# A change to a kernel

A Trainium2 kernel in Tile. Each change is traced through the code before it is run; then its result is given, and at the end why.

## The inputs

From the reference program:

~~~python
D_MODEL = 1024
BATCH = 1
SEQ = 256
DEPTH = 1
CHUNK = 64
Q_BLOCK = 128
EPS = 1e-6
NEG_INF = -1e30
N_ATTN_HEADS = 8
HEAD_DIM = D_MODEL // (2 * N_ATTN_HEADS)
V_HEAD_DIM = 2 * HEAD_DIM
QK_WIDTH = N_ATTN_HEADS * 2 * HEAD_DIM
ATTN_WIDTH = N_ATTN_HEADS * V_HEAD_DIM
D_RNN = (5 * D_MODEL) // 4
RNN_BLOCK = 64
N_RNN_BLOCKS = D_RNN // RNN_BLOCK
CONV_WIDTH = 4
RG_C = 8.0
N_BRANCH = 2
IN_SPLITS = (QK_WIDTH, 2 * QK_WIDTH, 2 * QK_WIDTH + ATTN_WIDTH,
             2 * QK_WIDTH + ATTN_WIDTH + D_RNN, 2 * QK_WIDTH + ATTN_WIDTH + 2 * D_RNN)
IN_COLS = 2 * QK_WIDTH + ATTN_WIDTH + 2 * D_RNN + N_BRANCH * D_MODEL
PEER_HEADS = 8
PEER_N_KEYS = 128
PEER_N_EXPERTS = PEER_N_KEYS ** 2
PEER_QDIM = 256
PEER_HALF = PEER_QDIM // 2
PEER_TOPK = 16
PEER_BLOCK = 128
N_HEADS = 8
HEAD_DIM_2 = 64
ATTN_WIDTH_2 = N_HEADS * HEAD_DIM_2
CONV_WIDTH_2 = D_MODEL // 2
CONV_KERNEL = 31
N_EXPERTS = 32
TOP_K = 4
D_EXPERT = D_MODEL
SWIGLU_LIMIT = 7.0
SWIGLU_ALPHA = 1.702
N_MOD = 6
def setup_inputs(seed=0):
    out = dict(first_inputs(seed))
    for name, value in second_inputs(seed + 1).items():
        if name != "x":
            out[name + "_2"] = value
    return out
def setup_inputs(seed=0):
    import zlib
    import numpy as np
    out = dict(_drawn_inputs(seed))
    spreads = {}
    factors = {'b_gate': 4.122,
     'q_norm_g': 2.845,
     'lambda_k2': 5.844,
     'b_rg_a': 7.416,
     'b_rg_x': 6.939,
     'b_ada_2': 2.706,
     'norm1_g_2': 7.014,
     'conv_b_2': 23.303,
     'conv_ln_g_2': 7.241,
     'conv_ln_b_2': 36.44,
     'b_router_2': 24.138,
     'b_exp_in_2': 27.671,
     'b_exp_out_2': 34.357,
     'norm2_g_2': 3.971}
    for name, (base, spread) in spreads.items():
        noise = np.random.default_rng([zlib.crc32(name.encode()), seed]).standard_normal(out[name].shape)
        drawn = base * np.exp(spread * noise) if base else spread * noise
        out[name] = jnp.asarray(drawn.astype(out[name].dtype))
    for name, factor in factors.items():
        out[name] = (out[name] * factor).astype(out[name].dtype)
    return out
~~~

## The kernel

This version passes the check below. Parts that the changes do not touch are left out, as marked.

~~~python
import heapq
import itertools
import math
from collections import deque
from contextlib import ExitStack
import concourse.bass as bass
import concourse.tile as tile
from concourse import mybir
from concourse._compat import with_exitstack
F32 = mybir.dt.float32
F32R = mybir.dt.float32r
U32 = mybir.dt.uint32
# ... lines 13 to 15 left out
OP = mybir.AluOpType
AX = mybir.AxisListType
PSUM = bass.MemoryType.PSUM
D = 1024
S = 256
NEG = -1e30
_COLS = [
# ... lines 23 to 33 left out
NCOLS = _n
MIX = (0.5, 1.5, 2, 2)
class Background:
# ... lines 37 to 40 left out
    def add(self, gen, delay=0.0):
        heapq.heappush(self.heap, (self.now + delay, self.n, gen))
        self.n += 1
    def step(self, us):
        self.now += us
        while self.heap and self.heap[0][0] <= self.now:
            _, n, gen = heapq.heappop(self.heap)
# ... lines 48 to 50 left out
    def drain(self):
        while self.heap:
            self.step(max(0.0, self.heap[0][0] - self.now))
# ... lines 54 to 63 left out
    def add(self, srcs, halves=2):
        self.todo.extend((s, halves) for s in srcs)
# ... lines 66 to 103 left out
def tile_kernel(ctx, tc, a, out, tap=None):
    nc = tc.nc
    tap = tap or (lambda name, t: None)
    ctx.enter_context(tc.manual_schedule())
    V, ACT, PE, GP = nc.vector, nc.scalar, nc.tensor, nc.gpsimd
    def pool(stack, name, bufs=1, space=None, side=None):
        kw = {}
        if space is not None:
            kw["space"] = space
        if side is not None:
            kw["side"] = side
        return stack.enter_context(tc.tile_pool(name=name, bufs=bufs, reuse_waits="tile", **kw))
    bg = Background()
    def products(ps, trios, start, stop):
        for n, (l, r) in enumerate(trios):
            PE.matmul(ps, l, r, start=start and n == 0, stop=stop and n == len(trios) - 1, skip_group_check=True)
        bg.step((0.107 if trios[0][1].shape[-1] <= 256 else 0.213) * len(trios))
    def by_channels(ps, w, act, start, stop, parts="hl"):
        (wh, wl), (ah, al) = w, act
        products(ps, [(wh, ah), (wh, al)] * ("h" in parts) + [(wl, ah)] * ("l" in parts), start, stop)
    def by_tokens(ps, act, w, start, stop, parts="hl"):
        (wh, wl), (ah, al) = w, act
        products(ps, [(ah, wh), (al, wh)] * ("h" in parts) + [(ah, wl)] * ("l" in parts), start, stop)
    def mm(ps, lhsT, rhs, start=True, stop=True):
        PE.matmul(ps, lhsT, rhs, start=start, stop=stop, skip_group_check=True)
    def kslice(kt):
        return slice(kt // 2 * 256 + kt % 2, kt // 2 * 256 + 256, 2)
    const = pool(ctx, "const")
    cols = const.tile([128, NCOLS], F32, name="cols")
    nc.scalar.dma_start(out=cols, in_=a["cols"])
    def col(name, i=0, n=1):
        o, w = _OFF[name]
        return cols[:, o + i:o + i + n]
    X = const.tile([128, 2, D], F32, name="X")
    for tt in range(2):
        nc.sync.dma_start(out=X[:, tt], in_=a["x"][tt * 128:(tt + 1) * 128])
    iota = const.tile([128, 128], F32, name="iota")
    GP.iota(iota, pattern=[[1, 128]], base=0, channel_multiplier=0, allow_small_or_imprecise_dtypes=True)
    diff = const.tile([128, 128], F32, name="diff")
    GP.iota(diff, pattern=[[1, 128]], base=0, channel_multiplier=-1, allow_small_or_imprecise_dtypes=True)
    ident = const.tile([128, 128], F32, name="ident")
    V.tensor_scalar(ident, diff, 0.0, None, op0=OP.is_equal)
    ones = const.tile([128, 128], F32, name="ones")
    V.memset(ones, 1.0)
    scr = const.tile([128, 2, 128], F32, name="scr")
    eps5 = const.tile([128, 1], F32, name="eps5")
# ... lines 150 to 155 stand in the diff
    stream.hip = pool(ws, "hi", 3)
    stream.lop = pool(ws, "lo", 2)
    w_in = a["w_in"]
    stream.add([w_in[cb, kh] for cb in range(15) for kh in range(2)])
    for nm, kt2 in (("w_br_attn", 4), ("w_br_rnn", 5), ("w_out", 4)):
        stream.add([a[nm][i] for i in range(kt2)])
    stream.add([a["w_peer_q"][cb, kh] for cb in range(4) for kh in range(2)])
    stream.add([a["peer_uT"][j] for j in range(64)])
    stream.add([a["peer_v"][j] for j in range(64)])
    for n in range(48):
        c = n // 16 * 2048 + n % 2 * 1024
        kt = n // 2 % 8
        stream.aside.append(a["w_ada_2"][kt * 128:(kt + 1) * 128, c:c + 1024])
# ... lines 169 to 173 left out
        stream.add([a[nm][i] for i in range(n2)])
    stream.load()
    def rsqrt(out, ms):
        GP.tensor_tensor(out=out, in0=ms, in1=nhalf.to_broadcast(list(ms.shape)), op=OP.pow)
    def power(pl, name, ms, n):
        r = pl.tile([128, n], F32, name=name)
        rsqrt(r, ms)
        return r
    def rms_rstd(src, pl, eps, junk):
        rs = []
        for tt in range(2):
            ss = pl.tile([128, 1], F32, name="ss")
            if tt:
                V.scalar_tensor_tensor(junk[1], src[:, 1], 1.0, src[:, 1], op0=OP.mult, op1=OP.mult, accum_out=ss)
            else:
                ACT.activation(junk[0], src[:, 0], AF.Square, accum_out=ss)
            V.tensor_scalar(ss, ss, 1.0 / D, eps, op0=OP.mult, op1=OP.add)
            rs.append(power(const, "rs%d" % tt, ss, 1))
            V.tensor_scalar(scr[:, tt], ident, rs[tt], None, op0=OP.mult)
        return rs
    def rotating(mem):
        n = {"ry": 0, "rj": 0}
        def tile(name):
            n[name] += 1
            o = 1024 * (name == "rj") + 512 * (n[name] % 2)
            return mem[:, o:o + 512]
        return tile
    def residual(banks, pl, eps, gain=None, scratch=None):
        scratch = scratch or (lambda n: pl.tile([128, 512], F32, name=n))
        rs = []
        ss = [pl.tile([128, 2], F32, name="ss2") for _ in range(2)]
        ys = list(banks)
        def mult(i):
            if gain is not None:
                ys[i] = scratch("ry")
                V.tensor_tensor(out=ys[i], in0=banks[i], in1=gain[:, i % 2 * 512:(i % 2 + 1) * 512], op=OP.mult)
        def add(i):
            x = X[:, i // 2, i % 2 * 512:(i % 2 + 1) * 512]
            V.tensor_tensor(out=x, in0=ys[i], in1=x, op=OP.add)
            ACT.activation(scratch("rj"), x, AF.Square, accum_out=ss[i // 2][:, i % 2:i % 2 + 1])
        def mean(tt):
            ms = pl.tile([128, 1], F32, name="ms")
            V.tensor_tensor(out=ms, in0=ss[tt][:, 0:1], in1=ss[tt][:, 1:2], op=OP.add)
            V.tensor_scalar(ms, ms, 1.0 / D, eps, op0=OP.mult, op1=OP.add)
            rs.append(power(const, "rs%d" % tt, ms, 1))
        def diag(tt):
            V.tensor_scalar(scr[:, tt], ident, rs[tt], None, op0=OP.mult)
        for f, n in ((mult, 0), (add, 0), (mult, 1), (add, 1), (mult, 2), (mean, 0), (add, 2), (mult, 3), (diag, 0),
                     (add, 3), (mean, 1), (diag, 1)):
            f(n)
        return rs
    def four_of(psS, psT, psO):
        s2 = psS.tile([128, 2, 512], F32, name="psS")
        return [s2[:, 0], s2[:, 1], psT.tile([128, 512], F32, name="psT"), psO.tile([128, 512], F32, name="psO")]
    def norm_T(src, tiles, put, rows=lambda kt: slice(kt * 128, (kt + 1) * 128)):
        ps = [p.tile([128, 512], F32, name=n) for p, n in tiles]
        for tt in range(2):
            for kt in range(8):
                mm(ps[kt % 4][:, kt // 4 * S + tt * 128:kt // 4 * S + (tt + 1) * 128], src[:, tt, rows(kt)], scr[:, tt],
                   kt < 4 and tt == 0, tt == 1)
            if tt == 0:
                stream.load()
                stream.ahead(1)
        for kt in range(8):
            put(kt, ps[kt % 4][:, kt // 4 * S:(kt // 4 + 1) * S])
            if kt == 1:
                stream.ahead(2, 2)
# ... lines 241 to 247 left out
    def wide_channels(banks, act, n):
        AH, AL = act
        for w, order in halves_of(n):
            for i, k, parts in order:
                hi, lo = w[k]
                for b in range(2):
                    c = slice((2 * i + b) * 128, (2 * i + b + 1) * 128)
                    by_channels(banks[i][:, b * S:(b + 1) * S], (hi[:, c], lo[:, c]), (AH[:, k], AL[:, k]),
                                k == 0 and b == 0, k == n - 1 and "l" in parts, parts)
    def tokens_product(banks, w, act, i, k, n, parts="hl"):
        tt, dh = divmod(i, 2)
# ... lines 259 to 269 stand in the diff
        stream.load()
        stream.ahead()
    def gated(ps, gate_):
        for i in range(4):
            m2 = gate_[:, 2 * i:2 * i + 2].rearrange("p b t -> p (b t)")
            V.tensor_tensor(out=m2, in0=ps[i], in1=m2, op=OP.mult)
            yield 1.2
    def mix(ps, gate_, other, mH, mL):
        n, m, H, L = [[t[:, 2 * i:2 * i + 2].rearrange("p b t -> p (b t)") for i in range(4)]
                      for t in (gate_, other, mH, mL)]
        def mult(i):
            V.tensor_tensor(out=n[i], in0=ps[i], in1=n[i], op=OP.mult)
            (GP if i else V).tensor_tensor(out=m[i], in0=m[i], in1=n[i], op=OP.add)
        def high(i):
            ACT.activation(H[i], m[i], AF.Copy)
# ... lines 285 to 302 left out
    def channels_half(ps, act, kg0, half, ktop):
        hi, lo = stream.next()
        AH, AL = act
        for b in range(4):
            for k in range(2):
                kg = kg0 + half * 2 + k
                c = slice(k * 512 + b * 128, k * 512 + (b + 1) * 128)
                by_channels(ps[b // 2][:, (b % 2) * S:(b % 2 + 1) * S], (hi[:, c], lo[:, c]), (AH[:, kg], AL[:, kg]),
                            kg == 0 and b % 2 == 0, kg == ktop)
    def tokens_half(ps, act, kg0, half, ktop):
        hi, lo = stream.next()
        AH, AL = act
        for k in range(2):
            kg = kg0 + half * 2 + k
            w = (hi[:, k * 512:(k + 1) * 512], lo[:, k * 512:(k + 1) * 512])
            for tt in range(2):
                t = slice(tt * 128, (tt + 1) * 128)
                by_tokens(ps[tt], (AH[:, kg, t], AL[:, kg, t]), w, kg == 0, kg == ktop)
    b1 = ExitStack()
    with b1:
        keep = pool(b1, "keep1")
        tmp = pool(b1, "tmp1", 2)
        small = pool(b1, "small1", 4)
        lin = pool(b1, "lin", 4, PSUM)
        psS = pool(b1, "psS", 1, PSUM)
        psT = pool(b1, "psT", 1, PSUM)
        psO = pool(b1, "psO", 1, PSUM)
        four = lambda: four_of(psS, psT, psO)
# ... lines 331 to 333 left out
        rs = rms_rstd(X, small, 1e-6, [qkv[:, 2, :D], qkv[:, 2, D:]])
# ... lines 335 to 348 left out
        GP.dma_start(out=lam, in_=a["lambdas"].partition_broadcast(128))
# ... lines 350 to 393 left out
        def qk_post(ps, which, hb4):
            qn, rr = [], []
            for tt in range(2):
                sq = tmp.tile([128, 512], F32, name="sq")
                ACT.activation(sq, ps[tt], AF.Square)
                ss = small.tile([128, 8], F32, name="qss")
                V.tensor_reduce(out=ss, in_=sq.rearrange("p (g d) -> p g d", d=64), axis=AX.X, op=OP.add)
                ms = small.tile([128, 8], F32, name="qms")
# ... lines 402 to 413 left out
            for tt in range(2):
# ... lines 415 to 417 left out
                ACT.activation(qT[which][:, hb4 * 4:(hb4 + 1) * 4, tt * 128:(tt + 1) * 128], pt, AF.Copy,
                               scale=col(("q_norm_g", "k_norm_g")[which]))
                yield 1.5
        def attention(h, tt):
# ... lines 422 to 433 left out
            for c in range(2):
                ACT.activation(e[:, c, :kl], ps[:, c, :kl], AF.Exp, scale=0.125, bias=m[:, c:c + 1],
                               accum_out=s[:, c:c + 1])
# ... lines 437 to 448 left out
            po = psO.tile([128, 512], F32, name="psO")
# ... lines 450 to 485 left out
            ps = [lin.tile([128, 512], F32, name="lin") for _ in range(2)]
# ... lines 487 to 496 left out
        sg = keep.tile([128, 16, S], F32, name="sg")
# ... lines 498 to 511 left out
                ps = psO.tile([128, 512], F32, name="psO")
# ... lines 513 to 519 left out
        def rnn_mid():
# ... lines 521 to 558 left out
            rHL.append((keep.tile([128, 10, S], F32R, name="Tt"), keep.tile([128, 10, S], F32R, name="At")))
# ... lines 560 to 567 left out
            ps = [lin.tile([128, 512], F32, name="lin") for _ in range(2)]
# ... lines 569 to 594 left out
        ps = [lin.tile([128, 512], F32, name="lin") for _ in range(4)]
        wide_channels(ps, rows[0], 8)
        bg.drain()
        tap("sg", sg)
        follow(gated(ps, sg[:, :8]))
        ps = four()
        wide_channels(ps, rHL[0], 10)
        mH = keep.tile([128, 8, S], F32R, name="hH")
        mL = keep.tile([128, 8, S], F32R, name="hL")
        follow(mix(ps, sg[:, 8:], sg[:, :8], mH, mL))
        ps = [lin.tile([128, 512], F32, name="lin") for _ in range(4)]
        wide_tokens(ps, (mH, mL), 8)
        rs = residual(ps, tmp, 1e-6, scratch=lambda n: tmp.tile([128, 512], F32, name="sq"))
    tap("xmid", X)
    b2 = ExitStack()
    with b2:
# ... lines 611 to 615 left out
        V.tensor_copy(out=iob, in_=iota[:, :, None].to_broadcast([128, 128, 4]))
# ... lines 617 to 621 left out
        lin = pool(us, "linu", 4, PSUM)
# ... lines 623 to 634 left out
        GP.dma_start(out=xd, in_=X)
        SK = qp.tile([128, 16, 128], F32, name="SK")
        GP.dma_start(out=SK, in_=a["sub_keysT"])
# ... lines 638 to 648 left out
        def routing(tt):
# ... lines 650 to 679 left out
            iF = rp.tile([128, 16, 16], F32, name="iF")
            V.tensor_copy(out=iF, in_=i16)
            pu = rp.tile([128, 2, 128], U32, name="pu")
# ... lines 683 to 698 left out
            for i in range(2):
                for hh in range(2):
                    r = slice(64 * hh, 64 * hh + 64)
                    eq = rp.tile([128, 64, 16], F32, name="eq")
# ... lines 703 to 721 left out
            ps = [lin.tile([128, 512], F32, name="lin") for _ in range(2)]
# ... lines 723 to 731 left out
            ps = lin.tile([128, 512], F32, name="lin")
# ... lines 733 to 757 left out
        def spread():
# ... lines 759 to 763 left out
            for t4 in range(S // 4):
# ... lines 765 to 777 left out
                if NA + j < 128:
                    ACT.activation(XB[:, j:, t], pj[:, NA + j:], AF.Copy)
# ... lines 780 to 791 left out
        ps = u_chunk()
        while scored[0] < 16:
            bg.step(0.5)
        qs.close()
        tap("sc", sc)
        xa = pool(b2, "xa")
        XA = xa.tile([128, NA, S], F32, name="XA")
# ... lines 799 to 802 left out
        bg.drain()
        tap("GT", GT)
# ... lines 805 to 808 left out
        gp_ = pool(gs, "gp", 2, side="right")
        slots.append([gp_.tile([128, 4, 128], F32, name=n, bufs=1) for n in ("Ag", "B")])
        def wsplit(j):
# ... lines 812 to 814 left out
            ACT.activation(wh, x_, AF.Copy)
# ... lines 816 to 818 left out
        bg.add(spread())
        for jp in range((128 - NA) // 2):
            ps = u_chunk()
            if 2 * jp + 2 == 128 - NA:
                bg.drain()
                gs.close()
                wp = pool(vs, "wp", 2)
                wx = {0: wsplit(0)}
            gelu(XB[:, 2 * jp:2 * jp + 2], ps)
        us.close()
        hbs.close()
        GP.dma_start(out=X, in_=xd)
# ... lines 831 to 845 stand in the diff
            i = 32 * ((v % 2) * 2 + half)
            return ident[:, i:i + 1], modr[:, v // 2]
        vp = pool(vs, "vp", 2, side="right")
        stream.wholep = pool(vs, "whole", 2)
        psV = pool(vs, "psV", 1, PSUM, side="right")
        acc = [[psV.tile([128, 512], F32, name="acc%d%d" % (tt, dh)) for dh in range(2)] for tt in range(2)]
        psC = pool(vs, "psC", 1, PSUM)
        psM = pool(vs, "psM", 1, PSUM)
        cs = vp.tile([128, 8], F32, name="cs", bufs=1)
        def silu_c():
            ACT.activation(cs, col("c_2", 0, 8), AF.Sigmoid)
            V.tensor_tensor(out=cs, in0=cs, in1=col("c_2", 0, 8), op=OP.mult)
            yield 0
        bg.add(silu_c(), 4)
        def mod_chunk(n):
            g, kt, h = n // 16, n // 2 % 8, n % 2
            acc_ = XA[:, 8 * g + 4 * h:8 * g + 4 * h + 4].rearrange("p j t -> p (j t)")
            raw, _ = stream.wholes.popleft()
# ... lines 864 to 867 left out
            if kt == 7 and h:
                bg.add(mod_rows(g), 2.5)
        def mod_rows(g):
            pm = psM.tile([128, 512], F32, name="psM")
            for q in range(4):
                part = XA[:, 8 * g + 2 * q:8 * g + 2 * q + 2].rearrange("p j t -> p (j t)")
                mm(pm[32 * q:32 * q + 32], ones[:, :32], part)
            yield 2.5
            V.tensor_tensor(out=modr[:, g], in0=pm, in1=modr[:, g], op=OP.add)
        def mod_columns():
            tap("modr", modr)
            pm_ = psC.tile([128, 3, 4, 4], F32, name="psC")
# ... lines 880 to 885 stand in the diff
            for j, gain in ((0, col("norm1_g_2", 0, 8)), (2, g2p.rearrange("p n j -> p (n j)"))):
                V.scalar_tensor_tensor(mc[:, j], mc[:, j], 1.0, gain, op0=OP.add, op1=OP.mult)
            yield 0
        def act(j, t):
            return [x_[:, t] for x_ in wx[j]]
        banks = [acc[tt][dh] for tt in range(2) for dh in range(2)]
        nmod = 0
        for w, order in halves_of(128):
            j = max(w)
            if j == 127:
                wx[127] = wsplit(127)
            else:
                wx = {j: wx[j], j + 1: wsplit(j + 1)}
            for i, k, parts in order:
                tokens_product(banks, w[k], act, i, k, 128, parts)
            if j >= 6:
                stream.load_aside()
            if stream.wholes and stream.age >= stream.wholes[0][1] + 3:
                mod_chunk(nmod)
                nmod += 1
                if nmod == 48:
                    bg.add(mod_columns(), 8)
        rs = residual(banks, vp, 1e-5, scratch=rotating(XA[:, 40:48].rearrange("p j t -> p (j t)")))
        vs.close()
    tap("x1", X)
    NE = 32
    C = 64
# ... lines 913 to 915 left out
    rings = [(pool(ctx, "ring1", RING1, side="right"), "w")] * RING1
# ... lines 917 to 927 left out
    def source(e, n, h, fixed):
        v, n = (w1v, n) if n < 4 else (w2v, n - 4)
        c = slice(0, 4 * D) if h is None else slice(2 * D * h, 2 * D * (h + 1))
        return v[e, n, :, c] if fixed else v[bass.ds(e, 1), n, :, c].rearrange("o p c -> p (o c)")
    def issue():
        p, n, h = chunks.popleft()
        if h is None:
            ring, name = rings[bigs[0] % (RING1 + RING2)]
            bigs[0] += 1
            w = ring.tile([128, 4 * D], F32, name=name)
        else:
            w = stream.rawp.tile([128, 2 * D], F32, name="raw")
# ... lines 940 to 944 left out
        issued.append((w, h))
# ... lines 946 to 949 left out
    def fetch(n):
        got = []
        while not got or got[-1][1] == 0:
            if not issued:
                issue()
            got.append(issued.popleft())
        w = 2 * D if n < 4 else D
        return [t[:, i:i + w] for t, _ in got for i in range(0, t.shape[-1], w)]
    def row(tiles, vec, dst):
        for half in range(2):
            i, r = mod_part(vec, half)
            p, name = tiles[half]
            pg = p.tile([128, 512], F32, name=name)
# ... lines 963 to 968 stand in the diff
        keep = pool(b3, "keep3")
        tmp = pool(b3, "tmp3", 2)
        small = pool(b3, "small3", 4)
        lin = pool(b3, "lin3", 4, PSUM)
        psS = pool(b3, "psS3", 1, PSUM)
        psT = pool(b3, "psT3", 1, PSUM)
        psO = pool(b3, "psO3", 1, PSUM)
        four = lambda: four_of(psS, psT, psO)
        hH = keep.tile([128, 8, S], F32R, name="hH")
        hL = keep.tile([128, 8, S], F32R, name="hL")
        sg = keep.tile([128, 16, S], F32, name="sg")
        def put3(kt, ps):
            ACT.activation(hH[:, kt], ps, AF.Identity, scale=mc[:, 0, kt:kt + 1], bias=mc[:, 1, kt:kt + 1])
            y = sg[:, kt % 4]
            V.tensor_scalar(y, ps, mc[:, 0, kt:kt + 1], mc[:, 1, kt:kt + 1], op0=OP.mult, op1=OP.add)
            (GP if kt > 1 else V).tensor_tensor(out=hL[:, kt], in0=y, in1=hH[:, kt].bitcast(F32), op=OP.subtract)
        norm_T(X, [(psT, "psT"), (psO, "psO"), (lin, "lin"), (lin, "lin")], put3)
        qk = keep.tile([128, 2, 4, S], F32, name="qk")
# ... lines 987 to 992 left out
        rowg = vt.rearrange("p a c -> p (a c)")
        z, e_, l_ = [sg[:, i] for i in range(3)]
        w_, F8 = sg[:, 12], sg[:, 13]
        nF8 = w_
        def setup2():
            V.memset(ap_[:, :, :30], 0.0)
            V.tensor_scalar(tri, diff, 0.0, NEG, op0=OP.is_gt, op1=OP.mult)
            yield 0
        bg.add(setup2(), 1)
        bf = sg[:, 8:10].rearrange("p a c -> p (a c)")
        GP.dma_start(out=bf, in_=a["b_exp_in_2"].rearrange("e (q c) -> (e q) c", q=4))
        def bias_parts():
            for j in range(3):
                bp = sg[:, 10 + j % 2].bitcast(BF16)
                ACT.activation(bp, bf, AF.Copy)
                yield 1
                if j < 2:
                    V.tensor_tensor(out=bf, in0=bf, in1=bp, op=OP.subtract)
# ... lines 1011 to 1016 stand in the diff
            ACT.activation(e_, e_, AF.Exp, scale=-1.0)
            yield 5
            V.tensor_scalar(w_, e_, 1.0, None, op0=OP.add)
            ACT.activation(l_, w_, AF.Ln)
            V.tensor_scalar(F8, w_, -1.0, None, op0=OP.add)
            V.tensor_tensor(out=e_, in0=e_, in1=F8, op=OP.subtract)
            ACT.activation(w_, l_, AF.Exp, scale=-1.0)
            yield 5
            V.tensor_tensor(out=e_, in0=e_, in1=w_, op=OP.mult)
            V.tensor_tensor(out=l_, in0=l_, in1=e_, op=OP.add)
            V.scalar_tensor_tensor(l_, z, 0.0, l_, op0=OP.min, op1=OP.subtract)
            yield 5
            one8 = sg[:, 3]
# ... lines 1030 to 1033 left out
        cw = col("conv_w_2", 0, 124).rearrange("p (b k) -> p b k", b=4)
        def tap_(dst, b, k):
            x_ = ap_[:, b, k:k + S]
            if k == 0:
                V.tensor_scalar(dst, x_, cw[:, b, 0:1], col("conv_b_2", b), op0=OP.mult, op1=OP.add)
            else:
                V.scalar_tensor_tensor(dst, x_, cw[:, b, k:k + 1], dst, op0=OP.mult, op1=OP.add)
        def convs():
# ... lines 1042 to 1045 left out
            part = sg[:, 8]
# ... lines 1047 to 1054 left out
        def conv_taps_pool(b):
            ACT.activation(cv[:, b], ap_[:, b, 0:S], AF.Identity, scale=cw[:, b, 0:1], bias=col("conv_b_2", b))
            for k in range(1, 31):
                p = sg[:, 14 + k % 2]
                ACT.activation(p, ap_[:, b, k:k + S], AF.Copy, scale=cw[:, b, k:k + 1])
                GP.tensor_tensor(out=cv[:, b], in0=cv[:, b], in1=p, op=OP.add)
# ... lines 1061 to 1064 left out
        def layer_norm():
            while waiting:
                yield 1
            pmu = psO.tile([128, 512], F32, name="psO")
            for b in range(4):
                mm(pmu[:, :S], ones, cv[:, b], b == 0, b == 3)
# ... lines 1071 to 1074 left out
            pv = psO.tile([128, 512], F32, name="psO")
# ... lines 1076 to 1094 left out
        def forget_attention(b, tt):
# ... lines 1096 to 1111 left out
            for hh in range(2):
                ACT.activation(e[:, hh, :kl], ps[:, hh, :kl], AF.Exp, scale=0.125, bias=m[:, hh:hh + 1],
                               accum_out=s[:, hh:hh + 1])
# ... lines 1115 to 1127 left out
            po = psO.tile([128, 512], F32, name="psO")
# ... lines 1129 to 1137 left out
        def heads():
            for b in range(4):
                for tt in range(2):
                    bg.add(forget_attention(b, tt))
                    yield 3.7
        for cb in range(9):
            ps = [lin.tile([128, 512], F32, name="lin") for _ in range(2)]
            for kh in range(2):
                for half in range(2):
                    (tokens_half if cb == 4 else channels_half)(ps, (hH, hL), kh * 4, half, 7)
            if cb < 2:
                b2_ = slice(2 * cb, 2 * cb + 2)
                val, gt = [p.rearrange("p (b t) -> p b t", b=2) for p in ps]
                sgt = sg[:, 4 + 2 * cb:6 + 2 * cb]
                ACT.activation(sgt, gt, AF.Sigmoid)
                V.tensor_tensor(out=ap_[:, b2_, 30:], in0=val, in1=sgt, op=OP.mult)
            for i in range(2):
                p = ps[i]
                pb = p.rearrange("p (b t) -> p b t", b=2)
                if cb in (2, 3):
                    ACT.activation(qk[:, cb - 2, 2 * i:2 * i + 2], pb, AF.Copy)
                elif cb == 4:
                    ACT.activation(vt[:, i], p, AF.Copy)
                elif cb > 4:
                    ACT.activation(sg[:, (cb - 5) * 4 + 2 * i:(cb - 5) * 4 + 2 * i + 2], pb, AF.Copy)
            if cb == 0:
                bg.add(convs(), 1.5)
            if cb == 1:
                bg.add(conv_taps_pool(3), 1.5)
                bg.add(layer_norm(), 40)
                pf_ = lin.tile([128, 512], F32, name="lin")
                hi, lo = stream.next()
                for kt in range(8):
                    c = slice(kt * 128, (kt + 1) * 128)
                    by_channels(pf_[:, :S], (hi[:, c], lo[:, c]), (hH[:, kt], hL[:, kt]), kt == 0, kt == 7)
                bg.add(forget_gates(pf_), 1)
            if cb == 4:
                bg.add(heads(), 1.5)
            if cb in (2, 4, 6, 8):
                issue()
        def gates():
            for i in range(2, 6):
                i %= 4
                ACT.activation(sg[:, 4 * i:4 * i + 4], sg[:, 4 * i:4 * i + 4], AF.Sigmoid)
                yield 1.5
        while heads_left:
            bg.step(0.5)
        bg.add(gates(), 4)
        bg.add(row([(psT, "psT")] * 2, "g1", rowg), 0)
        ps = [lin.tile([128, 512], F32, name="lin") for _ in range(4)]
        wide_channels(ps, (aH, aL), 4)
        bg.drain()
        follow(gated(ps, sg[:, 8:]))
        ps = four()
        wide_channels(ps, cHL[0], 4)
        mH = keep.tile([128, 8, S], F32R, name="hH")
# ... lines 1194 to 1201 stand in the diff
    keep = pool(ctx, "keep4")
    small = pool(ctx, "small4", 2)
    work = pool(ctx, "work4", 2)
    ps1 = pool(ctx, "ps1", 1, PSUM)
    psy = pool(ctx, "psy", 1, PSUM)
    psh = pool(ctx, "psh", 1, PSUM)
    psx = pool(ctx, "psx", 2, PSUM)
    psc = pool(ctx, "psc", 2, PSUM)
# ... lines 1210 to 1216 stand in the diff
    gx = keep.tile([128, 2, NX], F32, name="gx")
    nx = keep.tile([1, 1], I32, name="nx")
    ex = keep.tile([1, NX], I32, name="ex")
    b1p = keep.tile([96, 2 * D], BF16, name="b1p")
    GP.dma_start(out=b1p, in_=b1d.rearrange("j (e q) c -> (j e) (q c)", q=4))
    oh1 = keep.tile([96, NE], BF16, name="oh1")
    ohp = keep.tile([96, NE], BF16, name="ohp")
    perm = keep.tile([128, 6, NE], F32, name="perm")
    idt = keep.tile([1, NE], I32, name="idt")
    ohx = keep.tile([96, NX], BF16, name="ohx")
    pmod = keep.tile([128, 1], F32, name="pmod")
    fg = keep.tile([128, D], F32, name="fg")
    b2t = fg[:NE]
    GTt = keep.tile([NE, S], F32, name="GTt")
    rowg = keep.tile([128, D], F32, name="rowg")
    def one_hots(pos, first=lambda tt: None):
        P = work.tile([128, 2, 2, C], F32, name="P")
        for tt in range(2):
            first(tt)
            for e in range(2):
                V.tensor_scalar(P[:, tt, e], iota[:, 1:C + 1], pos(tt, e), rs[tt],
                                op0=OP.is_equal, op1=OP.mult)
        return P, work.tile([128, 8, 2, C], F32, name="xe")
    def dispatch(pair, half, parts=1):
        P, xe = pair
        n = 4 // parts
        for i in range(parts):
            px = psx.tile([128, n, 2 * C], F32, name="px")
            kts = range(4 * half + n * i, 4 * half + n * (i + 1))
            for k, kt in enumerate(kts):
                for tt in range(2):
                    mm(px[:, k], X[:, tt, kslice(kt)], P[:, tt].rearrange("p e c -> p (e c)"), k == 0 and tt == 0, tt == 1)
            for k, kt in enumerate(kts):
                ACT.activation(xe[:, kt].rearrange("p e c -> p (e c)"), px[:, k], AF.Identity,
                               scale=mc[:, 2, kt:kt + 1], bias=mc[:, 3, kt:kt + 1])
    def weights(pos, gates):
        Pg = work.tile([128, 2, 2, C], F32, name="Pg", bufs=1)
        for tt in range(2):
            for e in range(2):
                V.tensor_scalar(Pg[:, tt, e], iota[:, 1:C + 1], pos(tt, e), gates(tt, e),
                                op0=OP.is_equal, op1=OP.mult)
        return Pg
    def weights_T(Pg):
        pt = work.tile([128, 2, 128], F32, name="pt")
        pp = psx.tile([128, 2, 128], F32, name="px")
        for tt in range(2):
            PE.transpose(pp[:, tt], Pg[:, tt].rearrange("p e c -> p (e c)"), ident)
        V.tensor_copy(out=pt, in_=pp)
# ... lines 1265 to 1269 left out
    def product1(bank, parts, x, w, kt, first=True):
# ... lines 1271 to 1279 left out
    def gated_rows(pg, pu, cuts=1):
        n = pg.shape[-1]
        g, sgm = [work.tile([128, 512], F32, name=nm, bufs=1)[:, :n] for nm in ("g", "sgm")]
# ... lines 1283 to 1295 left out
    def stage1(xe, oh, fetch, before=None, x2=None, cuts=1):
        pg = ps1.tile([128, 512], F32, name="pg")
        pu = ps1.tile([128, 512], F32, name="pu")
        if x2:
            p2 = psy.tile([128, 512], F32, name="py").rearrange("p (a c) -> p a c", a=2)
        for kt in range(8):
# ... lines 1302 to 1320 left out
    def stage2(u, fetch, ys, par, p2=None, ys2=None, cuts=1):
# ... lines 1322 to 1328 left out
        if p2 is None:
            py = psy.tile([128, 512], F32, name="py")
        else:
            py = psx.tile([128, 512], F32, name="px")
            py2 = psx.tile([128, 256], F32, name="px")
# ... lines 1334 to 1343 left out
                ph = psc.tile([128, 2, 128], F32, name="pc")
                for j in range(2):
                    PE.transpose(ph[:, j], u[:, j:256:2], ident)
                hT2 = work.tile([128, 512], F32, name="sgm", bufs=1)[:, :256].rearrange("p (j t) -> p j t", j=2)
# ... lines 1348 to 1367 left out
    def more_slots():
        P = wr[:, 0:2]
        Pg = wr[:, 2:4]
        for tt in range(2):
# ... lines 1372 to 1375 left out
        px = psx.tile([128, 8, C2], F32, name="px")
        for kt in range(8):
            for tt in range(2):
                mm(px[:, kt], X[:, tt, kslice(kt)], P[:, tt], kt == 0 and tt == 0, tt == 1)
        for kt in range(8):
            V.tensor_scalar(xe2[:, kt], px[:, kt], mc[:, 2, kt:kt + 1], mc[:, 3, kt:kt + 1], op0=OP.mult, op1=OP.add)
        pp = psx.tile([128, 2, 128], F32, name="px")
        for tt in range(2):
            PE.transpose(pp[:C2, tt], Pg[:, tt], ident)
        V.tensor_copy(out=pt2, in_=pp[:C2])
    def combine(ys, pt, rows=128, first=False, more=None, then=None):
        for tt in range(2):
            for dh in range(2):
                pc = psc.tile([128, 512], F32, name="pc")
                c = slice(dh * 512, (dh + 1) * 512)
                if first:
                    mm(pc, GTt[:, tt * 128:(tt + 1) * 128], b2t[:, c], True, False)
                mm(pc, pt[:rows, tt], ys[:rows, c], not first, not more)
                if more:
                    mm(pc, more[1][:, tt], more[0][:, c], False, True)
                V.tensor_tensor(out=Y[:, tt, c], in0=pc, in1=(X if first else Y)[:, tt, c], op=OP.add)
# ... lines 1397 to 1401 left out
    def pair_of(q, first=lambda tt: None):
        return one_hots(columns(q, posm, perm[:, 0:2]), first)
    def pair_weights(q):
        return weights(columns(q, posm, perm[:, 0:2]), columns(q, gate, perm[:, 2:4]))
    def busiest():
        ps = psc.tile([128, 512], F32, name="pc")
        for tt in range(2):
            mm(ps[:, :NE], ones, sel[:, tt], tt == 0, tt == 1)
        V.tensor_copy(out=perm[:, 0:2], in_=posm)
        V.tensor_copy(out=perm[:, 2:4], in_=gate)
        V.tensor_copy(out=perm[:, 4], in_=ps[:, :NE])
        V.tensor_copy(out=perm[:, 5], in_=iota[:, :NE])
        v8 = small.tile([128, 8], F32, name="bv8")
        i8 = small.tile([128, 8], U32, name="bi8")
        V.max(out=v8, in_=perm[:, 4, :NE - 4])
        V.max_index(out=i8, in_max=v8, in_values=perm[:, 4, :NE - 4])
        b = small.tile([128, 1], F32, name="bF")
        V.tensor_copy(out=b, in_=i8[:, 0:1])
        hot, other = [small.tile([128, NE], F32, name=n) for n in ("bhot", "bother")]
        V.tensor_scalar(hot, iota[:, :NE], b, None, op0=OP.is_equal)
        V.tensor_scalar(other, hot, -1.0, 1.0, op0=OP.mult, op1=OP.add)
        V.memset(other[:, BUSY:BUSY + 1], 0.0)
        t = small.tile([128, 6, NE], F32, name="bt", bufs=1)
        to_busy, there = [small.tile([128, 6], F32, name=n) for n in ("btl", "bla")]
        V.tensor_tensor(out=t, in0=perm, in1=hot[:, None, :].to_broadcast([128, 6, NE]), op=OP.mult)
        V.tensor_reduce(out=to_busy, in_=t, axis=AX.X, op=OP.add)
        V.tensor_copy(out=there, in_=perm[:, :, BUSY])
        V.memset(hot[:, BUSY:BUSY + 1], 0.0)
        V.tensor_tensor(out=perm, in0=perm, in1=other[:, None, :].to_broadcast([128, 6, NE]), op=OP.mult)
        V.tensor_tensor(out=t, in0=hot[:, None, :].to_broadcast([128, 6, NE]),
                        in1=there[:, :, None].to_broadcast([128, 6, NE]), op=OP.mult)
        V.tensor_tensor(out=perm, in0=perm, in1=t, op=OP.add)
        V.tensor_copy(out=perm[:, :, BUSY], in_=to_busy)
        V.tensor_copy(out=idt, in_=perm[:1, 5])
        ids.append(idt)
        for j in range(3):
# ... lines 1438 to 1482 stand in the diff
            mm(ps[:, :NE], ones, sel[:, 0], True, False)
        mm(ps[:, :NE], utri, sel[:, tt], tt == 0, True)
        V.scalar_tensor_tensor(posm[:, tt], ps[:, :NE], 1.0, sel[:, tt], op0=OP.add, op1=OP.mult)
    pair = pair_of(0, positions)
    def gate_values():
        g4 = small.tile([128, 2, 4], F32, name="g4")
        gsum = small.tile([128, 2], F32, name="gsum")
        V.tensor_tensor(out=g4, in0=v8[:, :, :4], in1=v8[:, :, 0:1].to_broadcast([128, 2, 4]), op=OP.subtract)
        ACT.activation(g4, g4, AF.Exp)
        V.tensor_reduce(out=gsum, in_=g4, axis=AX.X, op=OP.add)
        V.reciprocal(gsum, gsum)
        V.tensor_tensor(out=g4, in0=g4, in1=gsum[:, :, None].to_broadcast([128, 2, 4]), op=OP.mult)
        for tt in range(2):
            V.tensor_tensor(out=eq[:, tt], in0=eq[:, tt], in1=g4[:, tt, :, None].to_broadcast([128, 4, NE]), op=OP.mult)
        V.tensor_reduce(out=gate, in_=eq.rearrange("p a k e -> p a e k"), axis=AX.X, op=OP.add)
        for j in range(3):
            r = slice(32 * j, 32 * j + 32)
            V.tensor_scalar(oh1[r], diff[r, r], 0.0, None, op0=OP.is_equal)
            V.tensor_scalar(pmod[r], diff[r, 32 * j:32 * j + 1], -1.0, None, op0=OP.mult)
    def extra_slots():
        cnt = small.tile([128, NE], F32, name="cnt")
        V.tensor_copy(out=cnt, in_=perm[:, 4])
        V.tensor_scalar(cnt[:, BUSY:BUSY + 1], cnt[:, BUSY:BUSY + 1], -float(C2), None, op0=OP.add)
        more = small.tile([128, 4, NE], F32, name="more")
        for j in range(3):
            V.tensor_scalar(more[:, j], cnt, float(C * (j + 1)), None, op0=OP.is_gt)
        V.tensor_tensor(out=more[:, 3], in0=more[:, 0], in1=more[:, 1], op=OP.add)
        V.tensor_tensor(out=more[:, 3], in0=more[:, 3], in1=more[:, 2], op=OP.add)
        cin = small.tile([128, NE], F32, name="cin")
        V.tensor_tensor_scan(out=cin, data0=ones[:, :NE], data1=more[:, 3], initial=0.0, op0=OP.mult, op1=OP.add)
        V.tensor_copy(out=nx, in_=cin[:1, NE - 1:NE])
        V.tensor_tensor(out=more[:, 3], in0=cin, in1=more[:, 3], op=OP.subtract)
        big = work.tile([128, 2, NX, NE], F32, name="ys", bufs=1)
        V.tensor_tensor(out=big[:, 0], in0=cin[:, None, :].to_broadcast([128, NX, NE]),
                        in1=iota[:, :NX, None].to_broadcast([128, NX, NE]), op=OP.is_le)
        es, eid = [small.tile([128, NX], F32, name=n) for n in ("es", "eid")]
        V.tensor_reduce(out=es, in_=big[:, 0], axis=AX.X, op=OP.add)
        V.tensor_tensor(out=big[:, 0], in0=es[:, :, None].to_broadcast([128, NX, NE]),
                        in1=iota[:, None, :NE].to_broadcast([128, NX, NE]), op=OP.is_equal)
        V.tensor_tensor(out=big[:, 1], in0=big[:, 0], in1=perm[:, None, 5].to_broadcast([128, NX, NE]), op=OP.mult)
        V.tensor_reduce(out=eid, in_=big[:, 1], axis=AX.X, op=OP.add)
        for j in range(3):
            r = slice(32 * j, 32 * j + 32)
            V.tensor_scalar(ohx[r], eid[r], pmod[r], None, op0=OP.is_equal)
        V.tensor_copy(out=ex, in_=eid[:1])
        V.tensor_tensor(out=big[:, 1], in0=big[:, 0], in1=more[:, None, 3].to_broadcast([128, NX, NE]), op=OP.mult)
        base = small.tile([128, NX], F32, name="base")
        V.tensor_reduce(out=base, in_=big[:, 1], axis=AX.X, op=OP.add)
        V.tensor_tensor(out=base, in0=base, in1=iota[:, :NX], op=OP.subtract)
        V.tensor_scalar(base, base, float(C), -float(C), op0=OP.mult, op1=OP.add)
        V.tensor_scalar(es, es, float(BUSY), -float(C2), op0=OP.is_equal, op1=OP.mult)
        V.tensor_tensor(out=base, in0=base, in1=es, op=OP.add)
        for tt in range(2):
# ... lines 1536 to 1570 left out
            ps = psc.tile([128, 512], F32, name="pc")
# ... lines 1572 to 1602 left out
    def final(tt, dh):
        c = slice(dh * 512, (dh + 1) * 512)
        (V if dh else GP).tensor_tensor(out=O[:, tt, c], in0=Y[:, tt, c], in1=fg[:, c], op=OP.mult)
        junk = work.tile([128, 512], F32, name="g", bufs=1)
        ACT.activation(junk, Y[:, tt, c], AF.Square, accum_out=fss[:, tt, dh:dh + 1])
        if tt and dh:
            ms, r = fss[:, :, 2], fss[:, :, 3]
# ... lines 1610 to 1620 left out
        V.tensor_copy(out=pcol, in_=posx[:, :, bass.ds(i, 1)].rearrange("p a o -> p (a o)"))
        gcol = work.tile([128, 2], F32, name="gcol")
        V.tensor_copy(out=gcol, in_=gx[:, :, bass.ds(i, 1)].rearrange("p a o -> p (a o)"))
        oh = work.tile([96, 1], BF16, name="xoh")
        V.tensor_copy(out=oh, in_=ohx[:, bass.ds(i, 1)])
# ... lines 1626 to 1633 left out
        for half in range(2):
# ... lines 1635 to 1641 left out
def _layout(inputs):
# ... lines 1643 to 1648 left out
    parts = {
# ... lines 1650 to 1656 left out
    cols = ca(np.concatenate([parts[k] if k in parts else colv(i[k]) for k, _ in _COLS], axis=1))
# ... lines 1658 to 1698 left out
~~~

## The check

Each version is built for the chip and then run in the instruction-level simulator with its race detector on. The run must end, and the outputs must be finite and agree with the reference within bounds. A version can fail by a data race, a semaphore race, a deadlock, NaN or inf, wrong values, a read of memory that it has not written, or a refusal by the build. The simulator fills memory that was never written with NaN and refuses most reads of bytes that still belong to an earlier tile. Tile gives a tile its slot at its first write; tiles of one tag take their slots in the order in which the code first writes them, while other ready work may be reordered; a deadlock over slots is found when the kernel is built.

## Change 1, to the kernel above

~~~diff
--- before.py
+++ after.py
@@ -150,6 +150,7 @@
     V.memset(eps5, 1e-5)
     nhalf = const.tile([128, 1], F32, name="nhalf")
     V.memset(nhalf, -0.5)
+    V.memset(const.tile([128, 8], F32, name="pad"), 0.0)
     ws = ExitStack()
     stream = Stream(nc)
     stream.rawp = pool(ctx, "raw", 3)
@@ -259,11 +260,13 @@
         c = slice(dh * 512, (dh + 1) * 512)
         by_tokens(banks[i], act(k, slice(tt * 128, (tt + 1) * 128)), (w[0][:, c], w[1][:, c]), k == 0,
                   k == n - 1 and "l" in parts, parts)
-    def wide_tokens(banks, act, n):
+    def wide_tokens(banks, act, n, done=lambda i: None):
         AH, AL = act
         for w, order in halves_of(n):
             for i, k, parts in order:
                 tokens_product(banks, w[k], lambda k, t: (AH[:, k, t], AL[:, k, t]), i, k, n, parts)
+                if k == n - 1 and "l" in parts:
+                    done(i)
     def follow(gen):
         bg.add(gen)
         bg.step(0)
@@ -831,15 +834,15 @@
         modp = pool(ctx, "modp", side="right")
         modr = modp.tile([128, 3, 512], F32, name="modr")
         GP.dma_start(out=modr, in_=a["b_ada_2"])
-        mc = modp.tile([128, 4, 8], F32, name="mc")
+        mc = modp.tile([128, 6, 8], F32, name="mc")
         wr = modp.tile([128, 8, 32], F32, name="wr")
         g2p = modp.tile([128, 4, 2], F32, name="g2p")
         o2 = _OFF["norm2_g_2"][0]
         with nc.allow_non_contiguous_dma(reason="a column's order"):
             for h in range(2):
                 for j in range(2):
-                    nc.scalar.dma_start(out=g2p[64 * h:64 * h + 64, :, j], in_=a["cols"][j::2, o2 + h:o2 + 8:2])
-                    nc.scalar.dma_start(out=wr[64 * h:64 * h + 64, j::2], in_=a["w_router_2"][j::2, h::2])
+                    GP.dma_start(out=g2p[64 * h:64 * h + 64, :, j], in_=a["cols"][j::2, o2 + h:o2 + 8:2])
+                    GP.dma_start(out=wr[64 * h:64 * h + 64, j::2], in_=a["w_router_2"][j::2, h::2])
         VEC = {"sh1": 0, "sc1": 1, "g1": 2, "sh2": 3, "sc2": 4, "g2": 5}
         def mod_part(name, half):
             v = VEC[name]
@@ -880,6 +883,7 @@
             for g in range(3):
                 for k in range(4):
                     mm(pm_[:, g, :, k], modr[:, g, kslice(k) if g else slice(k * 128, (k + 1) * 128)], ident[:, 0:128:32])
+                    yield 1
             for j, nm in enumerate(("sc1", "sh1", "sc2", "sh2")):
                 g, v = divmod(VEC[nm], 2)
                 V.tensor_copy(out=mc[:, j].rearrange("p (h k) -> p h k", h=2), in_=pm_[:, g, 2 * v:2 * v + 2])
@@ -963,6 +967,16 @@
             mm(pg, i.to_broadcast([128, 128]), r)
             ACT.activation(dst[:, half * 512:(half + 1) * 512], pg, AF.Copy)
             yield 2
+    NR = 32
+    route = pool(ctx, "route", side="right")
+    lg = route.tile([128, 2, NR], F32, name="lg")
+    crow = route.tile([128, NR], F32, name="crow")
+    v8 = route.tile([128, 2, 8], F32, name="v8")
+    i8 = route.tile([128, 2, 8], U32, name="i8")
+    iF = route.tile([128, 2, 8], F32, name="i8f")
+    eq = route.tile([128, 2, 4, NR], F32, name="eq4")
+    sel = route.tile([128, 2, NR], F32, name="sel")
+    utri = scr[:, 0]
     b1d = pool(ctx, "b1d", space=bass.MemoryType.DRAM).tile([3, 128, 512], BF16, name="b1d")
     b3 = ExitStack()
     with b3:
@@ -1011,6 +1025,18 @@
                     yield 1
                 GP.dma_start(out=b1d[j], in_=bp)
         bg.add(bias_parts(), 20)
+        def router_setup():
+            e = eq.rearrange("p a k e -> p (a k) e")
+            GP.tensor_tensor(out=e, in0=wr, in1=mc[:, 3, :, None].to_broadcast([128, 8, NR]), op=OP.mult)
+            yield 3
+            GP.tensor_tensor(out=wr, in0=wr, in1=mc[:, 2, :, None].to_broadcast([128, 8, NR]), op=OP.mult)
+            V.tensor_reduce(out=lg[:, 0], in_=e.rearrange("p k e -> p e k"), axis=AX.X, op=OP.add)
+            yield 2
+            pr = psO.tile([128, 512], F32, name="psO")
+            mm(pr[:, :NR], ones, lg[:, 0], True, False)
+            mm(pr[:, :NR], col("b_router_2")[:NR].to_broadcast([NR, 128]), ident[:NR, :NR], False, True)
+            ACT.activation(crow, pr[:, :NR], AF.Copy)
+        bg.add(router_setup(), 26)
         def forget_gates(pf_):
             V.tensor_scalar(z, pf_[:, :S], col("b_forget_2"), None, op0=OP.add)
             V.scalar_tensor_tensor(e_, z, -1.0, z, op0=OP.mult, op1=OP.max)
@@ -1194,8 +1220,60 @@
         mL = keep.tile([128, 8, S], F32R, name="hL")
         follow(mix(ps, sg[:, :8], sg[:, 8:], mH, mL))
         ps = [lin.tile([128, 512], F32, name="lin") for _ in range(4)]
-        wide_tokens(ps, (mH, mL), 8)
-        rs = residual(ps, tmp, 1e-5, gain=rowg, scratch=rotating(qk.rearrange("p a b t -> p (a b t)")))
+        scratch = rotating(qk.rearrange("p a b t -> p (a b t)"))
+        xT = sg[:, :8]
+        tb = four()
+        ss = [small.tile([128, 2], F32, name="ss2") for _ in range(2)]
+        rs = [None, None]
+        pl = []
+        def logits(tt, kts):
+            for kt in kts:
+                mm(pl[0][:, tt * NR:(tt + 1) * NR], xT[:, kt, tt * 128:(tt + 1) * 128], wr[:, kt], tt == 0 and kt == 0, kt == 7)
+        def mean(tt):
+            ms = small.tile([128, 1], F32, name="ms")
+            V.tensor_tensor(out=ms, in0=ss[tt][:, 0:1], in1=ss[tt][:, 1:2], op=OP.add)
+            V.tensor_scalar(ms, ms, 1.0 / D, 1e-5, op0=OP.mult, op1=OP.add)
+            rs[tt] = power(const, "rs%d" % tt, ms, 1)
+        def choose(tt):
+            V.scalar_tensor_tensor(lg[:, tt], pl[0][:, tt * NR:(tt + 1) * NR], rs[tt], crow, op0=OP.mult, op1=OP.add)
+            V.max(out=v8[:, tt], in_=lg[:, tt])
+            V.max_index(out=i8[:, tt], in_max=v8[:, tt], in_values=lg[:, tt])
+            V.tensor_copy(out=iF[:, tt], in_=i8[:, tt])
+            V.tensor_tensor(out=eq[:, tt], in0=iF[:, tt, :4, None].to_broadcast([128, 4, NR]),
+                            in1=iota[:, None, :NR].to_broadcast([128, 4, NR]), op=OP.is_equal)
+            V.tensor_reduce(out=sel[:, tt], in_=eq[:, tt].rearrange("p k e -> p e k"), axis=AX.X, op=OP.add)
+        def router_bank(i):
+            tt, half = divmod(i, 2)
+            c = slice(half * 512, half * 512 + 512)
+            t = slice(tt * 128, tt * 128 + 128)
+            x = X[:, tt, c]
+            y = scratch("ry")
+            V.tensor_tensor(out=y, in0=ps[i], in1=rowg[:, c], op=OP.mult)
+            V.tensor_tensor(out=x, in0=y, in1=x, op=OP.add)
+            yield (2.0, 2.4, 2.2, 2.2)[i]
+            for k in range(4):
+                PE.transpose(tb[i][:, k * 128:(k + 1) * 128], X[:, tt, kslice(4 * half + k)], ident)
+            xk = xT[:, 4 * half:4 * half + 4, t]
+            tk = tb[i].rearrange("p (k t) -> p k t", k=4)
+            if i == 3:
+                V.tensor_copy(out=xk[:, :2], in_=tk[:, :2])
+                ACT.activation(xk[:, 2:], tk[:, 2:], AF.Copy)
+            else:
+                ACT.activation(xk, tk, AF.Copy)
+            ACT.activation(scratch("rj"), x, AF.Square, accum_out=ss[tt][:, half:half + 1])
+            if half:
+                mean(tt)
+            if not pl:
+                pl.append(lin.tile([128, 512], F32, name="lin"))
+            if i:
+                yield (None, 1.3, 1.0, 1.0)[i]
+                logits(tt, range(4 * half if tt else 0, 4 * half + 4))
+            if half:
+                yield 0
+                choose(tt)
+        GP.tensor_scalar(utri, diff, 0.0, None, op0=OP.is_gt)
+        wide_tokens(ps, (mH, mL), 8, lambda i: bg.add(router_bank(i)))
+        bg.drain()
     tap("x3", X)
     ws.close()
     rings += [(pool(ctx, "ring2", RING2), "w")] * RING2
@@ -1210,7 +1288,6 @@
     while bigs[0] < RING1 + RING2:
         issue()
     Y = keep.tile([128, 2, D], F32, name="Y")
-    sel = keep.tile([128, 2, NE], F32, name="sel")
     gate = keep.tile([128, 2, NE], F32, name="gate")
     posm = keep.tile([128, 2, NE], F32, name="posm")
     posx = keep.tile([128, 2, NX], F32, name="posx")
@@ -1438,45 +1515,8 @@
             r = slice(32 * j, 32 * j + 32)
             V.tensor_scalar(ohp[r], perm[r, 5], pmod[r], None, op0=OP.is_equal)
     GP.dma_start(out=b2t, in_=a["b_exp_out_2"])
-    h2T = Y.rearrange("p a (k t) -> p (a k) t", t=S)
-    utri = work.tile([128, 512], F32, name="sgm", bufs=1)[:, :128]
-    ones4 = perm[:, 0]
-    for j in range(4):
-        r = slice(32 * j, 32 * j + 32)
-        GP.tensor_copy(out=ones4[r], in_=ident[r, r])
-    def put4(kt, ps):
-        sc_, sh_ = mc[:, 2, kt:kt + 1], mc[:, 3, kt:kt + 1]
-        if kt % 2:
-            V.tensor_scalar(h2T[:, kt], ps, sc_, sh_, op0=OP.mult, op1=OP.add)
-        else:
-            ACT.activation(h2T[:, kt], ps, AF.Identity, scale=sc_, bias=sh_)
-    norm_T(X, [(ps1, "pg"), (ps1, "pu"), (psx, "px"), (psx, "px")], put4, kslice)
-    tap("h2T", h2T)
-    V.tensor_scalar(utri, diff, 0.0, None, op0=OP.is_gt)
-    pr = psy.tile([128, 512], F32, name="py")
-    for kt in range(8):
-        r = slice(kt % 4 * 32, kt % 4 * 32 + 32)
-        mm(pr[r, :S], wr[:, kt], h2T[:, kt], kt < 4, kt > 3)
-    lgT = work.tile([128, 512], F32, name="g", bufs=1)[:, :S]
-    V.tensor_scalar(lgT, pr[:, :S], col("b_router_2"), None, op0=OP.add)
-    lg = psc.tile([128, 2, NE], F32, name="pc")
-    for tt in range(2):
-        mm(lg[:, tt], lgT[:, tt * 128:(tt + 1) * 128], ones4, tt == 0, tt == 1)
     for _ in row([(psc, "pc"), (psh, "ph")], "g2", rowg):
         pass
-    v8 = small.tile([128, 2, 8], F32, name="v8")
-    i8 = small.tile([128, 2, 8], U32, name="i8")
-    for tt in range(2):
-        V.max(out=v8[:, tt], in_=lg[:, tt])
-    for tt in range(2):
-        V.max_index(out=i8[:, tt], in_max=v8[:, tt], in_values=lg[:, tt])
-    iF = small.tile([128, 2, 8], F32, name="i8f")
-    V.tensor_copy(out=iF, in_=i8)
-    eq = small.tile([128, 2, 4, NE], F32, name="eq4")
-    for tt in range(2):
-        V.tensor_tensor(out=eq[:, tt], in0=iF[:, tt, :4, None].to_broadcast([128, 4, NE]),
-                        in1=iota[:, None, :NE].to_broadcast([128, 4, NE]), op=OP.is_equal)
-    V.tensor_reduce(out=sel, in_=eq.rearrange("p a k e -> p a e k"), axis=AX.X, op=OP.add)
     def positions(tt):
         ps = psc.tile([128, 512], F32, name="pc")
         if tt:
~~~

### Trace

**Step 1. Hunks in order.**
- A 32-byte `pad` tile in `const`, memset by V.
- `wide_tokens` gains a `done(i)` callback.
- `mc` grows from 4 to 6 rows; the `g2p` and `wr` loads move from the ACT to the GP queue.
- `mod_columns` yields after each of its 12 matmuls (bank `psC`).
- A `route` pool holds `lg, crow, v8, i8, iF, eq, sel`; `utri` becomes `scr[:, 0]`.
- `router_setup` uses `eq`, `wr`, `mc`, one `psO` tile.
- The final residual of b3 becomes four `router_bank` generators: X, `qk` scratch, `four()` banks, a fifth `lin` tile, `sg[:, :8]`.
- The old `sel` and the old router (`h2T`, `ones4`, `put4`, `norm_T`, logits, top-k) go.

**Step 2. Pad, `mc`, DMA queues.** Readers of `mc` use rows 0 to 3 only, so rows 4 and 5 stay unwritten and unread. Each moved `wr` load is 64 partitions by 4 rows by 32 floats, 256 runs; each `g2p` load is 256 single elements. They stay inside `allow_non_contiguous_dma`, have no transpose, and cast nothing. Consumers are ordered by Tile's tracking. No objection.

**Step 3. Can `mod_columns` outlive `psC`?** It now needs 8 + 12 us before `mc` is written, and `vs.close()` has no printed drain before it. Chunks start once `j >= 6` plus an age of 3, and the `whole` pool holds 2 tiles, so about two chunks come per four `j` and the 48th comes near `j` = 102. Each `j` costs 4 banks x 3 matmuls x 0.213 = 2.56 us, so about 25 trips leave some 60 us. `load_aside` is not printed; the stated pace gives large slack over 12 extra microseconds. `modr[:, 2]` is written at 2.5 + 2.5 = 5 us, before the 8 us delay. Each matmul has start and stop on its own columns; clearing bits leaves earlier data alone, as the Trainium skill's PSUM page states. The interleaved matmuls go to other banks.

**Step 4. `router_setup` arithmetic.** `eq` [128,2,4,32] viewed `(a k)` is [128,8,32], matching `wr`. `e = wr * mc[:, 3]` reads the raw `wr`; only afterwards is `wr` multiplied by `mc[:, 2]`. The names tuple makes row 2 `sc2` and row 3 `sh2`. The reduce over k gives `lg[:, 0]`, and `ones` sums it over channels into every token row. So logits = rs * sum(x * sc * w) + sum(sh * w) + bias, the same algebra as `put4` then the product. Both `wr` operations are on GP, each Q7 core touching its own partitions, and Tile supplies the waits.

**Step 5. The bias term.** `col("b_router_2")[:NR].to_broadcast([NR, 128])` against `ident[:32, :32]` gives `b[n]` in each row. The old code added the whole column to four quadrants and summed them through `ones4`. The two agree if partitions 32 to 127 of that column are zero, and disagree if each quadrant holds a quarter. `_layout` is left out, so this stays unverified. Shapes are legal: K = 32 at partition 0 after K = 128 into the same columns, start then no start, one queue.

**Step 6. Does `pr` fight others for `psO`?** There is one slot. `router_setup` begins at about 26 us and issues `pr` near 31. The four halves of a `cb` cost 24 matmuls x 0.107 each, 10.3 us in all (`cb` 4, in `tokens_half`, about the same). `layer_norm` starts 40 us after `cb` 1, near 60; `heads` starts after `cb` 4, past 50. The `norm_T` bank is already read. Both matmuls and the ACT read of `pr` sit in one generator step with no yield, so no other tile can be interleaved. No cycle arises.

**Step 7. `done`.** It fires under the same condition that passes `stop` for bank `i`, so the sum is complete. First, middle and last k: k = 0 does nothing, k = 4 nothing, k = 7 with "l" adds `router_bank(i)`. `bg.drain()` finishes the last one inside b3.

**Step 8. `router_bank(i)`, first part.** `y = ps[i] * rowg[:, c]` has one PSUM input. `rowg` is `vt`, written by `row("g1")`, drained earlier; the later rebinding of `rowg` follows the drain. Scratch: `ry` uses floats 0 to 1023 and `rj` 1024 to 2047 of `qk`, which holds 2048; the heads are finished. For i = 0, `kslice(0..3)` covers columns 0 to 511; for i = 1, `kslice(4..7)` covers 512 to 1023, exactly the half just updated.

**Step 9. Transposes.** Four 128-column fp32 outputs fill one 2 KiB bank of `tb[i]`. The preceding `four()` tiles are last read by `mix`, whose outputs `wide_tokens` has already consumed. `xT = sg[:, :8]` is mix's gate operand `n`, dead after `m + n`. For i = 3, V and ACT both read `tb[3]`: is that a PSUM collision? Both reads go through one tile, and Tile serialises two engines on a bank within a tensor; no collision.

**Step 10. Fifth `lin` tile.** Four slots hold `ps[0..3]`. `pl[0]` is first written in bank 1's logits, after bank 0's V read of `ps[0]` was issued; nothing accesses `ps[0]` later. The PE wait is on an earlier V instruction, so no deadlock.

**Step 11. Accumulation order in `pl`.** i = 1: tt 0, range(0, 8), start at kt 0. i = 2: tt 1, range(0, 4), no start. i = 3: range(4, 8), stop at 7. Bank 2 must follow bank 1, otherwise its partial sums lose their bits. Bank 1's logits come at t1 + 3.7, bank 2's at t2 + 3.2, so t2 - t1 must exceed 0.5 us. `halves_of` is left out. The `wx` handling at `j == 127` implies that the last two k's come together; six matmuls per bank then give a 1.28 us stagger, enough. Bank 0's `xT` at t0 + 2.0 precedes t1 + 3.7. Bank 2's own bits are clear after bank 1's start, so it overwrites columns 32 to 63 first and then adds.

**Step 12. `mean` and `choose`.** `ss[0]` halves come from banks 0 and 1 before `mean(0)`; `ss[1]` likewise. `choose(0)` reads columns 0 to 31 of `pl` after their stop; Tile orders it with bank 2's writes. The operands are one PSUM, one SBUF, one [128,1] scalar. `rs[tt]` is filled by `mean` before `choose`.

**Step 13. Removed block.** `positions` now reads `utri` from `scr[:, 0]`, written on GP from `diff`; scr's last reader was b3's `norm_T`. `gate_values` finds `v8`, `eq`; `sel` has the same shape; `rs` lives in `const`. `busiest` writes all six rows of `perm`, `more_slots` reuses `wr` later. `Y` no longer holds `h2T`, and `combine(first=True)` adds X. The `route` pool adds 1856 bytes; the total cannot be formed.

**Step 14. Weighing.** No certain fault was found. Open are the bias column's padding (F), the stagger in `halves_of` (F), and space (H). The riskiest new access is bank 2's non-start matmul into `pl[0]`, closed by the `yield (None, 1.3, 1.0, 1.0)[i]` delays over the bank stagger. The forecast is a pass.

Verdict before the run: it passes the check (chance of passing: 77 in 100).

### Result

The version passed the check. It also gave the right result on a Trainium2 chip.

## Why change 1 passed

A near version read memory that it had not written, or went out of bounds:

~~~text
RuntimeError: Attempt to read data for psum tensor lin_14162 (id: 340) accessed memory that's potentially conflicting with
  - lin_14002 (line 1222, id: 333)
~~~

From that version to this one:

~~~diff
--- before.py
+++ after.py
@@ -151,5 +151,5 @@
     nhalf = const.tile([128, 1], F32, name="nhalf")
     V.memset(nhalf, -0.5)
-    const.tile([128, 8], F32, name="pad")
+    V.memset(const.tile([128, 8], F32, name="pad"), 0.0)
     ws = ExitStack()
     stream = Stream(nc)
@@ -835,5 +835,5 @@
         modr = modp.tile([128, 3, 512], F32, name="modr")
         GP.dma_start(out=modr, in_=a["b_ada_2"])
-        mc = modp.tile([128, 4, 8], F32, name="mc")
+        mc = modp.tile([128, 6, 8], F32, name="mc")
         wr = modp.tile([128, 8, 32], F32, name="wr")
         g2p = modp.tile([128, 4, 2], F32, name="g2p")
@@ -1266,6 +1266,7 @@
             if not pl:
                 pl.append(lin.tile([128, 512], F32, name="lin"))
-            yield (3.0, 1.3, 1.0, 1.0)[i]
-            logits(tt, range(4 * half, 4 * half + 4))
+            if i:
+                yield (None, 1.3, 1.0, 1.0)[i]
+                logits(tt, range(4 * half if tt else 0, 4 * half + 4))
             if half:
                 yield 0
~~~

The fragile place is the fifth `lin` tile, `pl[0]`. It reuses the bank of an earlier `ps` tile, whose `has_written` bits those matmuls left set. The PSUM page gives the rule: a matmul without `first_mm` adds where the bit is set, so it takes in old bytes. Only the `tt == 0 and kt == 0` matmul has the start flag, so it must be issued first.

Here `range(4 * half if tt else 0, 4 * half + 4)` makes bank 1 issue kt 0 to 7 of tt 0 in one call, start first. Bank 2's call follows if the banks finish more than 0.5 us apart (3.7 against 3.2).

The near version let bank 0 issue kt 0 to 3 at t0 + 5.0 (2.0 + 3.0), and bank 1 issue kt 4 to 7 at t1 + 3.7 (2.4 + 1.3). Bank 1 then goes first, without start, whenever t1 - t0 is under 1.3 (`halves_of` is left out). Its accumulation reads bytes of the old tile. The message names exactly such a pair, `lin_14162` conflicting with `lin_14002`; line 1222 is the `ps = [lin.tile(...)` of `wide_tokens`, and the only `lin` tile made after it is `pl[0]`. `choose` reads only columns that a matmul has already written, so the refused read is that of a matmul without start issued before the start. The `pad` and `mc` edits do not touch this bank.

The trace in hindsight. Step 11 decided it: it found that the start matmul must precede the others and compared the delays. It named only lost partial sums as the danger; the stale bits of the previous tile are the other half, and those are what the near run met. The 0.5 us threshold, 1.28 us stagger and 1856 bytes recount correctly. Steps 3, 5 and 11 rested on left-out lines: the load pace, the padding of the `b_router_2` column, `halves_of` and the body of `Background.step`. The pass settles that the column's first 32 partitions hold the whole bias, and that the space suffices for this version, and shows that bank order held in the built program.

To carry over. When matmuls of one accumulation bank are issued from separately delayed generators, compute the issue time of the one carrying the start flag against every other, and check which earlier tile left bits in that bank.
